# A change to a kernel

A Trainium2 kernel in raw Bass. Each change is traced through the code before it is run; then its result is given, and at the end why.

## The inputs

From the reference program:

~~~python
D_MODEL = 1024
BATCH = 1
SEQ = 512
DEPTH = 2
N_MIXERS = 4
HEAD_DIM = 64
ROPE_THETA = 10000.0
NORM_EPS = 1e-6
PLE_DIM = 256
Q_BLOCK = 128
NEG_INF = -1e30
DIFF_HEADS = D_MODEL // (2 * HEAD_DIM)
DIFF_VDIM = 2 * HEAD_DIM
DIFF_IN = 4 * DIFF_HEADS * HEAD_DIM + DIFF_HEADS * DIFF_VDIM
DIFF_OUT = DIFF_HEADS * DIFF_VDIM
DIFF_LAMBDA_STD = 0.1
NSA_HEADS = D_MODEL // HEAD_DIM
NSA_GROUPS = 4
NSA_CMP_LEN = 32
NSA_CMP_STRIDE = 16
NSA_CMP_HIDDEN = 128
NSA_SLC_BLOCK = 64
NSA_TOPN = 16
NSA_N_LOCAL = 2
NSA_WINDOW = 512
NSA_Q_CHUNK = 16
NSA_FORCE_BONUS = 1e4
NSA_IN = NSA_HEADS * HEAD_DIM + 6 * NSA_GROUPS * HEAD_DIM + 3 * NSA_HEADS
NSA_OUT = NSA_HEADS * HEAD_DIM
MOBA_HEADS = D_MODEL // HEAD_DIM
MOBA_BLOCK = 256
MOBA_TOPK = 3
MOBA_Q_CHUNK = 8
MOBA_IN = 3 * MOBA_HEADS * HEAD_DIM
MOBA_OUT = MOBA_HEADS * HEAD_DIM
DIL_PATTERNS = ((128, 1), (512, 4), (2048, 16))
DIL_HEADS = 8
DIL_Q_BLOCK = 64
DIL_IN = len(DIL_PATTERNS) * 3 * DIL_HEADS * HEAD_DIM
~~~

The reference program's inputs, by name, type and shape:

~~~text
x: float32 [1, 512, 1024]
p: float32 [2, 1, 512, 256]
positions: int32 [1, 512]
norm_gains: float32 [2, 4, 1024]
ple_norm_g: float32 [2, 1024]
ple_gate_w: float32 [2, 1024, 1024]
ple_proj_w: float32 [2, 256, 1024]
ffn_w_up: float32 [2, 1024, 5632]
ffn_conv_w: float32 [2, 3, 5632]
ffn_conv_b: float32 [2, 5632]
ffn_w_down: float32 [2, 2816, 1024]
diff_w_in: float32 [1, 1024, 3072]
diff_w_out: float32 [1, 1024, 1024]
diff_lam_q1: float32 [1, 64]
diff_lam_k1: float32 [1, 64]
diff_lam_q2: float32 [1, 64]
diff_lam_k2: float32 [1, 64]
diff_subln_g: float32 [1, 128]
nsa_w_in: float32 [1, 1024, 2608]
nsa_w_out: float32 [1, 1024, 1024]
nsa_ck_pos: float32 [1, 32, 64]
nsa_ck_w1: float32 [1, 32, 64, 128]
nsa_ck_w2: float32 [1, 128, 64]
nsa_cv_pos: float32 [1, 32, 64]
nsa_cv_w1: float32 [1, 32, 64, 128]
nsa_cv_w2: float32 [1, 128, 64]
moba_w_in: float32 [0, 1024, 3072]
moba_w_out: float32 [0, 1024, 1024]
dil_w_in: float32 [0, 1024, 4608]
dil_w_out: float32 [0, 512, 1024]
~~~

## The kernel

This version passes the check below. Parts that the changes do not touch are left out, as marked.

~~~python
from contextlib import ExitStack, contextmanager
import math
import numpy as np
import concourse.bass as bass
import concourse.mybir as mybir
F32 = mybir.dt.float32
F32R = mybir.dt.float32r
BF16 = mybir.dt.bfloat16
I32 = mybir.dt.int32
ALU = mybir.AluOpType
ACT = mybir.ActivationFunctionType
AX = mybir.AxisListType
P = 128
SEQ = 512
D = 1024
TT = SEQ // P
KT = D // P
HEAD = 64
HALF = D // 2
# ... lines 20 to 24 left out
NEWTON = 3
DIFF_HEADS = D // (2 * HEAD)
LAMBDA_INIT = 0.8 - 0.6 * math.exp(-0.3 * 0)
GROUPS = 4
GHEADS = D // HEAD // GROUPS
# ... lines 30 to 38 left out
RING = 4
RAW = 2
PLAN, _at = {}, 0
for _name, _n in (("v", 8), ("qk", 2 * DIFF_HEADS), ("out0", 8), ("up0", 2 * FT), ("down0", FT),
                  ("gate0a", 4), ("ple0", 2), ("gate0b", 4),
                  ("cmp", GROUPS), ("branch", 1), ("group", 4 * GROUPS), ("out1", 8), ("up1", 2 * FT),
                  ("down1", FT), ("gate1a", 4), ("ple1", 2), ("gate1b", 4)):
    PLAN[_name] = _at
    _at += _n
UNITS = _at
# ... lines 49 to 53 left out
PI_2 = float(np.float32(TWO_PI - PI_1))
PI_3 = float(np.float32(TWO_PI - PI_1 - PI_2))
ROUND = 1.5 * 2.0 ** 23
PI_MAX = float(np.nextafter(np.float32(math.pi), np.float32(0)))
# ... lines 58 to 63 left out
    def link(self, ins):
        self.step(ins)
        self.engine.wait_ge(self.sem, self.base + self.n)
    def wait(self, last):
        self.engine.wait_ge(self.sem, self.base + self.n - last)
    @contextmanager
    def loop(self, start, end, per):
        before = self.base + self.n
        with self.engine.Fori(start, end) as i:
            self.base, self.n = before + per * (i - start), 0
            yield i
            assert self.n == per, (self.n, per)
        self.base, self.n = before + per * (end - start), 0
def trunk(nc, x_in, w_in, const_in, gain_in, conv_in, subln_in, lam_in, pos_in, pT_in, w1_in,
          cpos_in, w2_in, out):
    ctx = ExitStack()
    with ctx:
        def sb(name, shape, dt=F32, on=ctx):
            return on.enter_context(nc.sbuf_tensor(name, shape, dt))
        x = sb("x", [P, TT, D])
        nT_hi = sb("nT_hi", [P, KT, SEQ], F32R)
        nT_lo = sb("nT_lo", [P, KT, SEQ], F32R)
        w_raw = [sb(f"w_raw{i}", [P, D]) for i in range(RAW)]
        w_hi = [sb(f"w_hi{i}", [P, D], F32R) for i in range(RING)]
        w_lo = [sb(f"w_lo{i}", [P, D], F32R) for i in range(RING)]
        cosT = sb("cosT", [P, SEQ])
        sinT = sb("sinT", [P, SEQ])
        g_pre = sb("g_pre", [P, D])
        g_post = sb("g_post", [P, D])
        xn = sb("xn", [P, D])
        ident = sb("ident", [P, P])
        ident_b = sb("ident_b", [P, P], BF16)
        causal_b = sb("causal_b", [P, P], BF16)
        conv = sb("conv", [P, 4 * 2 * FT])
# ... lines 98 to 103 stand in the diff
        subg = sb("subg", [P, 1])
        neg_lam = sb("neg_lam", [P, 1])
        lam = sb("lam", [P, 4])
        junk = sb("junk", [P, D], BF16)
        y0 = sb("y0", [P, TT, HALF])
        nm = sb("nm", [P, TT, 2])
        sums = sb("sums", [P, 2, TT, 2])
        st1 = sb("st1", [P, 4])
        osum = sb("osum", [P, 3, TT])
        coef = sb("coef", [P, 2, TT])
        st2 = sb("st2", [P, 2, TT, 2])
        cst = sb("cst", [P, 3, TT * GHEADS])
        def overlay(*parts):
            with ExitStack() as on:
                return [sb(*part, on=on) for part in parts]
        const, pos_i, ang, turn, xn0, red, lam_v, lam_p = overlay(
            ("const", [P, C_ALL], F32), ("pos_i", [P, SEQ], I32), ("ang", [P, SEQ], F32),
            ("turn", [P, SEQ], F32), ("xn0", [P, TT, D], F32), ("red", [P, SEQ], F32), ("lam_v", [P, 4, HEAD], F32), ("lam_p", [P, 2, HEAD], F32))
        (V, oT0_hi, oT0_lo, qT0, qT1, kT0, kT1, sh, t1, t2, q_sh, q_t1, pr, amix, pT, o_raw, o_nrm, o_sq) = overlay(
            ("V", [P, TT, D], F32), ("oT0_hi", [P, KT, SEQ], F32R), ("oT0_lo", [P, KT, SEQ], F32R),
            ("qT0", [P, SEQ], F32), ("qT1", [P, SEQ], F32), ("kT0", [P, SEQ], F32), ("kT1", [P, SEQ], F32),
            ("sh", [P, SEQ], F32), ("t1", [P, SEQ], F32), ("t2", [P, SEQ], F32),
            ("q_sh", [P, SEQ], F32), ("q_t1", [P, SEQ], F32),
            ("pr", [P, 2, 2, SEQ], F32), ("amix", [P, 2, SEQ], F32), ("pT", [P, 2, SEQ], F32),
            ("o_raw", [P, TT, P], F32), ("o_nrm", [P, TT, P], F32), ("o_sq", [P, TT, P], F32))
        qT, kT = [qT0, qT1], [kT0, kT1]
        hT_hi, hT_lo = overlay(("hT_hi", [P, FT, SEQ], F32R), ("hT_lo", [P, FT, SEQ], F32R))
        pe_raw, pe_hi, pe_lo, sg = overlay(
            ("pe_raw", [P, 2, SEQ], F32), ("pe_hi", [P, 2, SEQ], F32R), ("pe_lo", [P, 2, SEQ], F32R),
            ("sg", [P, TT, HALF], F32))
        keep1 = [("oT1_hi", [P, KT, SEQ], F32R), ("oT1_lo", [P, KT, SEQ], F32R),
                 ("kcmp", [P, GROUPS, N_PAD], F32), ("kc", [P, GROUPS, 2, N_PAD], F32R), ("Vblk", [P, GROUPS, GHEADS * HEAD], F32),
                 ("gates", [P, TT, 3 * D // HEAD], F32)]
        (oT1_hi, oT1_lo, kcmp, kc, Vblk, gates, w1k, w1v, KR, VR, hid_k, hid_v, w2, cbias, gT, ksh, kt1) = overlay(
            *keep1, ("w1k", [P, CMP_LEN // 2, CMP_HIDDEN], F32), ("w1v", [P, CMP_LEN // 2, CMP_HIDDEN], F32),
            ("KR", [P, CMP_STRIDE // 2, GROUPS + 1, N_PAD], F32), ("VR", [P, CMP_STRIDE // 2, GROUPS + 1, N_PAD], F32),
            ("hid_k", [P, GROUPS, N_PAD], F32), ("hid_v", [P, GROUPS, N_PAD], F32),
            ("w2", [P, 2, HEAD], F32), ("cbias", [P, 2], F32), ("gT", [P, SEQ], F32),
            ("ksh", [HEAD, SEQ], F32), ("kt1", [HEAD, SEQ], F32))
        (_, _, _, _, _, _, cm, Vg, vT, Kh, Kl, Q0, Q1, Q2, Q3, gp, gpT, sc, pc, pcT, oc,
         og) = overlay(
            *[("again_" + n, s, d) for n, s, d in keep1],
            ("cm", [P, 2, TT * N_PAD], F32),
            ("Vg", [P, TT, P + HEAD], F32), ("vT", [P, SEQ], F32),
            ("Kh", [P, 2, SEQ], F32R), ("Kl", [P, 2, SEQ], F32R),
            ("Q0", [P, SEQ], F32R), ("Q1", [P, SEQ], F32R), ("Q2", [P, SEQ], F32R), ("Q3", [P, SEQ], F32R),
            ("gp", [P, 2, 2, SEQ], F32), ("gpT", [P, 2, 2, SEQ], F32),
            ("sc", [P, TT, GHEADS, N_PAD], F32), ("pc", [P, TT, GHEADS, N_PAD], F32),
            ("pcT", [P, TT, P], F32), ("oc", [P, TT, GHEADS, HEAD], F32),
            ("og", [P, TT, P], F32))
        Q = [Q0, Q1, Q2, Q3]
        gsh, gt1 = xn[:, 0:SEQ], xn[:, SEQ:2 * SEQ]
        opair = y0
        banks_a = ctx.enter_context(nc.psum_tensor("banks_a", [P, 4, 512], F32))
        banks_b = ctx.enter_context(nc.psum_tensor("banks_b", [P, 4, 512], F32))
        A, B = [banks_a[:, n, :] for n in range(4)], [banks_b[:, n, :] for n in range(4)]
        names = """
# ... lines 161 to 167 stand in the diff
        aff_done gateconv_done conv_done gelu_done h_done hhi_done hlo_done
        ple_in pehi_done pelo_done sig_done xhalf_done
        cmpw_in kr_done shifted_done gsig_done gatesT_done hid_done gelc_done kv_done kvc_done kchi_done kclo_done pad_ready cm_in
        groupkv_done ghi_done glo_done gkx_done vT_done vTt_done vg_done
        csc_done cexp_in cexp_done cp_done cpT_done cpTc_done coc_done oc_done
        gscores_done gnegmax_done gprobs_done gT_done gpTa_done gpTv_done gpv_done
        oread_done opair_done goT_done goThi_done goTlo_done
        out_done chain_act chain_dve chain_pool
        """.split()
        S = {n: ctx.enter_context(nc.semaphore(n)) for n in names}
        block = ctx.enter_context(nc.Block())
        def tok(t):
            return slice(t * P, (t + 1) * P)
        def side(m):
            return slice(m * HEAD, (m + 1) * HEAD)
        def by_token(cols, odd):
            return cols.rearrange("p (n j o) -> p o j n", j=CMP_STRIDE // 2, o=2)[:, odd, :, :]
        def xT_banks(q, t):
            return ((A[0], A[1]), (A[2], A[3]), (B[0], B[1]), (B[2], B[3]))[t] if q == 0 else (B[0], B[1])
        def normed(q, t):
            return xn0[:, t, :] if q == 0 else xn[:, :]
        @block.sync
        def _(sp):
            for t in range(TT):
                sp.dma_start(x[:, t, :], x_in[:, t, :]).then_inc(S[f"x_in{t}"], 16)
                if t < RAW:
                    sp.dma_start(w_raw[t][:, :], w_in[t, :, :]).then_inc(S[f"w_in{t}"], 16)
            with sp.Fori(1, UNITS // RAW) as i:
# ... lines 196 to 199 left out
            for u in range(UNITS // RAW * RAW, UNITS):
                sp.wait_ge(S["w_lo_done"], u + 1 - RAW)
                sp.dma_start(w_raw[u % RAW][:, :], w_in[u, :, :]).then_inc(S[f"w_in{u % RAW}"], 16)
            for t in range(TT):
                sp.wait_ge(S["x_updated"], 4 * (3 * LAYERS - 1) + t + 1)
# ... lines 205 to 207 left out
        def _(pool):
# ... lines 209 to 212 left out
            def low(k, slot, u1):
                pool.wait_ge(S["w_hi_done"], u1)
                pool.tensor_tensor(w_lo[slot][:, :], w_raw[k % RAW][:, :], w_hi[slot][:, :].bitcast(F32),
                                   ALU.subtract).then_inc(S["w_lo_done"], 1)
            def lows(start, end):
                whole = (end - start) // RING
                with pool.Fori(0, whole) as i:
                    for k in range(RING):
                        low(start + k, (start + k) % RING, start + i * RING + (k + 1))
                for u in range(start + whole * RING, end):
                    low(u, u % RING, u + 1)
            def o_normed(h):
                pool.wait_ge(S["ovar_done"], h + 1)
                v, e, y = osum[:, 0, :], osum[:, 1, :], osum[:, 2, :]
                link(pool.tensor_tensor(v, v, coef[:, 0, :], ALU.mult))
                for n in range(NEWTON):
                    link(pool.tensor_tensor(e, y, y, ALU.mult))
                    link(pool.tensor_tensor(e, e, v, ALU.mult))
                    link(pool.tensor_tensor(e, e, coef[:, 1, :], ALU.add))
                    last = pool.tensor_tensor(y, y, e, ALU.mult)
                    if n < NEWTON - 1:
                        link(last)
                last.then_inc(S["orinv_done"], 1)
                pool.wait_ge(S["orinv_done"], h + 1)
                pool.wait_ge(S["oraw_done"], h + 1)
                pool.tensor_tensor(o_nrm[:, :, :], o_raw[:, :, :], y.unsqueeze(2).broadcast_to([P, TT, P]),
                                   ALU.mult).then_inc(S["onrm_done"], 1)
            def query_rope(h, p):
                pool.wait_ge(S["qhalf_done"], h - 1)
                link(pool.tensor_tensor(q_sh[:, :], q_sh[:, :], sinT[:, :], ALU.mult))
                pool.tensor_tensor(qT[p][:, :], q_t1[:, :], q_sh[:, :], ALU.add).then_inc(S["qrope_done"], 1)
            ahead = PLAN["qk"] + RING + 4
            lows(0, ahead)
            with chain.loop(0, (DIFF_HEADS - 2) // 2, 2 * (4 * NEWTON + 1)) as i:
                for p in range(2):
                    u = ahead + 2 * p
                    low(u, u % RING, u + 4 * i + 1)
                    query_rope(2 * i + (p + 2), p)
                    o_normed(2 * i + p)
# ... lines 252 to 258 stand in the diff
            link = chain.link
            def signal(ins, name, value):
                ins.then_inc(S[name], 1)
                act.wait_ge(S[name], value)
            def w_high(u, i=0, per=0):
                if u >= UNITS:
                    return
                if u >= RING:
                    act.wait_ge(S["units_done"], u + 1 - RING + per * i)
                act.wait_ge(S[f"w_in{u % RAW}"], 16 * (u // RAW + 1) + 16 * (per // RAW) * i)
                act.activation(w_hi[u % RING][:, :], w_raw[u % RAW][:, :], ACT.Copy).then_inc(S["w_hi_done"], 1)
            def square(src, accum):
# ... lines 271 to 277 stand in the diff
                link(square(x[:, t, 0:HALF], ss[:, 2, t:t + 1]))
                link(act.activation(ss[:, 0, t:t + 1], ss[:, 2, t:t + 1], ACT.Identity, bias=eps[:, :]))
            def stats(q, t):
                act.wait_ge(S["x_updated"], 4 * (q - 1) + t + 1)
                link(square(x[:, t, HALF:D], ss[:, 1, t:t + 1]))
                root(q, t)
            def input_stats(t):
                act.wait_ge(S[f"x_in{t}"], 16)
                link(square(x[:, t, :], ss[:, 1, t:t + 1]))
                root(0, t)
            def nT_high(q, t):
                for b, bank in enumerate(xT_banks(q, t)):
                    act.wait_ge(S["xT_done"], 8 * q + 2 * t + b + 1)
                    signal(act.activation(nT_hi[:, 4 * b:4 * b + 4, tok(t)],
                                          bank.rearrange("p (k n) -> p k n", k=4), ACT.Copy),
                           "nhi_done", 8 * q + 2 * t + b + 1)
            def gains(q, r):
                if q:
                    act.wait_ge(S["nlo_done"], 8 * q)
                act.dma_start(g_pre[:, :], gain_in[GAINS * (q // 3) + 2 * (q % 3), :, :]).then_inc(S["gain_in"], 16)
                if r is not None:
                    act.dma_start(g_post[:, :], gain_in[GAINS * (r // 2) + 1 + 2 * (r % 2), :, :])\
                        .then_inc(S["gpost_in"], 16)
            def output_norm(r, phase, name, n, q, asked=0):
                U = PLAN[name]
                for k in range(asked, n // 2):
                    w_high(U + k + RING)
                act.wait_ge(S["units_done"], U + n // 2)
                for t in range(TT):
                    signal(square(B[t], yss[:, 0, t:t + 1]), "ysq_done", 4 * r + t + 1)
                    link(act.activation(yst[:, 0, t:t + 1], yss[:, 0, t:t + 1], ACT.Identity, bias=eps[:, :]))
                root_table()
                for k in range(n // 2, n - 4):
                    w_high(U + k + RING)
                def y_stats(t):
# ... lines 313 to 316 left out
                    link(square(A[t], yss[:, 1, t:t + 1]))
                    signal(act.activation(yst[:, 1, t:t + 1], yss[:, 1, t:t + 1], ACT.Sqrt, bias=yst[:, 0, t:t + 1]),
                           "ystd_done", 4 * r + t + 1)
                def x_stats(t):
                    act.wait_ge(S["xfirst_done"], 4 * r + t + 1)
                    first_stats(t)
                    stats(q, t)
# ... lines 324 to 339 left out
            def mlp(layer, name):
                U = PLAN[name]
                def pair(i, p, peeled):
# ... lines 343 to 352 left out
                    w_high(U + RING + 2 * p, i, RING)
# ... lines 354 to 357 left out
                    w_high(U + RING + 2 * p + 1, i, RING)
# ... lines 359 to 364 left out
                    for p in range(2):
                        pair(i, p, False)
            def embed(layer, q, phase):
                Ua, Up, Ub = (PLAN[f"gate{layer}a"], PLAN[f"ple{layer}"], PLAN[f"gate{layer}b"])
                act.wait_ge(S["units_done"], Ua)
                act.dma_start(pe_raw[:, :, :], pT_in[layer, :, :, :]).then_inc(S["ple_in"], 16)
                act.wait_ge(S["ple_in"], 16 * (layer + 1))
                signal(act.activation(pe_hi[:, :, :], pe_raw[:, :, :], ACT.Copy), "pehi_done", layer + 1)
                for k in range(4):
                    w_high(Ua + k + RING)
                def sigmoid(half, t, bank):
                    signal(act.activation(sg[:, t, :], bank[t][:, :], ACT.Sigmoid), "sig_done",
                           8 * layer + 4 * half + t + 1)
                for t in range(TT):
                    sigmoid(0, t, A)
                for k in range(2):
                    w_high(Up + k + RING)
                def second(t):
                    if t < TT - 1:
                        act.wait_ge(S["tile_done"], 3 * phase + t + 1)
                    else:
                        act.wait_ge(S["units_done"], Ub + 4)
                    act.wait_ge(S["xhalf_done"], 4 * layer + t + 1)
                    sigmoid(1, t, B)
                if layer == LAYERS - 1:
                    for t in range(TT):
                        second(t)
                    return
# ... lines 393 to 411 stand in the diff
            act.dma_start(const[:, :], const_in).then_inc(S["consts_in"], 16)
            gains(0, 0)
            act.wait_ge(S["consts_ready"], 2)
            root_table()
            input_stats(0)
            w_high(0)
            input_stats(1)
            nT_high(0, 0)
            w_high(1)
            input_stats(2)
            nT_high(0, 1)
            input_stats(3)
            nT_high(0, 2)
            nT_high(0, 3)
            w_high(2)
            w_high(3)
            act.wait_ge(S["consts_ready"], 5)
            act.dma_start(pos_i[:, :], pos_in).then_inc(S["pos_in"], 16)
            act.dma_start(lam_v[:, :, :], lam_in).then_inc(S["lamv_in"], 16)
            act.dma_start(subg[:, :], subln_in).then_inc(S["sub_in"], 16)
            act.dma_start(conv[:, :], conv_in[0, :, :]).then_inc(S["conv_in"], 16)
            UV = PLAN["v"] + RING
            w_high(UV)
            w_high(UV + 1)
            act.wait_ge(S["rope_in"], 1)
            signal(act.activation(sinT[:, :], red[:, :], ACT.Sin, scale=const[:, C_SIGN:C_SIGN + 1]), "rope_tab", 1)
            act.wait_ge(S["rope_in"], 2)
            signal(act.activation(cosT[:, :], turn[:, :], ACT.Sin), "rope_tab", 2)
# ... lines 440 to 489 left out
            UH = PLAN["qk"] + RING
# ... lines 491 to 494 left out
            with chain.loop(0, (DIFF_HEADS - 4) // 2, 2) as i:
                for p in range(2):
                    head(2 * i + (p + 1), (p + 1) % 2, i=i, per=4, u=UH + 5 + 2 * p)
            for h in range(DIFF_HEADS - 3, DIFF_HEADS):
                head(h, h % 2, keys=h < DIFF_HEADS - 1, queries=h < DIFF_HEADS - 2, u=UH + 3 + 2 * h)
            o_out(DIFF_HEADS - 1)
            w_high(PLAN["out0"] + RING)
            oT_high(DIFF_HEADS - 1)
# ... lines 503 to 514 left out
            for g in range(GROUPS):
                w_high(PLAN["cmp"] + RING + g)
# ... lines 517 to 519 left out
            w_high(PLAN["cmp"] + RING + GROUPS)
            act.wait_ge(S["units_done"], PLAN["branch"] + 1)
# ... lines 522 to 529 left out
            link(act.activation(gates[:, :, :], A[3].rearrange("p (t n) -> p t n", t=TT)[:, :, 0:3 * D // HEAD],
# ... lines 531 to 546 left out
            def group(g, first, i=0, u=0, per=0):
# ... lines 548 to 594 left out
                act.wait_ge(S["units_done"], PLAN["group"] + 4 * g + 4)
# ... lines 596 to 603 left out
                gexps(*seq[1])
                for n, (h, k) in enumerate(seq):
                    gp_turned(h, k)
                    if n + 2 < len(seq):
                        gexps(*seq[n + 2])
                    if n == 1:
                        w_high(u + 3, i, per)
            UG = PLAN["group"] + RING
            group(0, True, u=UG)
            with chain.loop(1, GROUPS, 1) as g:
                group(g, False, i=g, u=UG, per=4)
            w_high(PLAN["out1"] + RING)
            for m in range(2):
                goT_high(2 * GROUPS - 2 + m, m)
            output_norm(2, 3, "out1", 8, 4, asked=1)
            gains(5, 3)
            mlp(1, "up1")
            output_norm(3, 4, "down1", FT, 5)
            embed(1, None, 5)
        @block.vector
        def _(dve):
            chain = Chain(dve, S["chain_dve"])
            link = chain.link
            def signal(ins, name, value):
                ins.then_inc(S[name], 1)
                dve.wait_ge(S[name], value)
            def prepare(q, t):
                if t == 0:
# ... lines 632 to 639 stand in the diff
                                             ALU.mult, ALU.mult).then_inc(S["xn_done"], 1)
            def nT_low(q, t):
                for b, bank in enumerate(xT_banks(q, t)):
                    dve.wait_ge(S["nhi_done"], 8 * q + 2 * t + b + 1)
                    signal(dve.tensor_tensor(nT_lo[:, 4 * b:4 * b + 4, tok(t)],
                                             bank.rearrange("p (k n) -> p k n", k=4),
                                             nT_hi[:, 4 * b:4 * b + 4, tok(t)].bitcast(F32), ALU.subtract),
                           "nlo_done", 8 * q + 2 * t + b + 1)
            def output_norm(r, phase, name, n, q):
                U = PLAN[name]
                dve.wait_ge(S["gpost_in"], 16 * (r + 1))
                for t in range(TT):
                    dve.wait_ge(S["ysq_done"], 4 * r + t + 1)
                    signal(dve.tensor_tensor(y0[:, t, :], B[t], g_post[:, 0:HALF], ALU.mult), "y0_done", 4 * r + t + 1)
                def update(t):
                    dve.wait_ge(S["ystd_done"], 4 * r + t + 1)
                    link(dve.reciprocal(yst[:, 2, t:t + 1], yst[:, 1, t:t + 1]))
                    scale = yst[:, 2, t:t + 1]
                    dve.scalar_tensor_tensor(x[:, t, 0:HALF], y0[:, t, :], scale, x[:, t, 0:HALF], ALU.mult, ALU.add)\
                        .then_inc(S["xfirst_done"], 1)
                    link(dve.scalar_tensor_tensor(A[t], A[t], scale, g_post[:, HALF:D], ALU.mult, ALU.mult))
# ... lines 661 to 675 stand in the diff
                s_, a_, b_ = tmp
                chain.step(dve.tensor_tensor(a_, bank[rows, :], cosT[rows, :], ALU.mult))
                link(dve.stream_shuffle(s_, bank[rows, :], [(n + 16) % 32 for n in range(32)]))
                link(dve.scalar_tensor_tensor(b_, s_, scale, sinT[rows, :], ALU.mult, ALU.mult))
                signal(dve.scalar_tensor_tensor(dst, a_, scale, b_, ALU.mult, ALU.add), name, value)
            def rope_in_bank(bank, name, value, tmp, scale):
                t_, s_ = tmp
                link(dve.scalar_tensor_tensor(t_, bank, scale, sinT[:, :], ALU.mult, ALU.mult))
                chain.step(dve.scalar_tensor_tensor(bank, bank, scale, cosT[:, :], ALU.mult, ALU.mult))
                link(dve.stream_shuffle(s_, t_, [(n + 16) % 32 for n in range(32)]))
                signal(dve.tensor_tensor(bank, bank, s_, ALU.subtract), name, value)
            def mlp(layer, name):
                def pair(i, p):
                    j = 2 * i + p
                    def taps(v, dst, bank):
                        f = j + v * FT
                        dve.wait_ge(S["aff_done"], 2 * FT * layer + 2 * j + v + 1)
                        link(dve.scalar_tensor_tensor(dst[:, 1:SEQ], bank[:, 0:SEQ - 1], conv[:, bass.ds(4 * f + 1, 1)],
                                                      dst[:, 1:SEQ], ALU.mult, ALU.add))
                        last = dve.scalar_tensor_tensor(dst[:, 2:SEQ], bank[:, 0:SEQ - 2], conv[:, bass.ds(4 * f, 1)],
                                                        dst[:, 2:SEQ], ALU.mult, ALU.add)
                        signal(last, ("gateconv_done", "conv_done")[v], FT * layer + j + 1)
                    taps(0, y0[:, p, :], A[2 * p])
                    taps(1, y0[:, 2 + p, :], A[2 * p + 1])
                    dve.wait_ge(S["gelu_done"], FT * layer + j + 1)
                    signal(dve.tensor_tensor(y0[:, 2 + p, :], y0[:, 2 + p, :], y0[:, p, :], ALU.mult), "h_done",
                           FT * layer + j + 1)
                    dve.wait_ge(S["hhi_done"], FT * layer + j + 1)
                    signal(dve.tensor_tensor(hT_lo[:, bass.ds(j, 1), :].rearrange("p a n -> p (a n)"), y0[:, 2 + p, :],
                                             hT_hi[:, bass.ds(j, 1), :].rearrange("p a n -> p (a n)").bitcast(F32),
                                             ALU.subtract), "hlo_done", FT * layer + j + 1)
                dve.wait_ge(S["conv_in"], 16 * (layer + 1))
                with chain.loop(0, FT // 2, 4) as i:
                    for p in range(2):
                        pair(i, p)
            def embed(layer, q, phase):
                Up = PLAN[f"ple{layer}"]
                dve.wait_ge(S["pehi_done"], layer + 1)
                signal(dve.tensor_tensor(pe_lo[:, :, :], pe_raw[:, :, :], pe_hi[:, :, :].bitcast(F32), ALU.subtract),
                       "pelo_done", layer + 1)
                dve.wait_ge(S["units_done"], Up + 1)
                for t in range(TT):
                    dve.wait_ge(S["sig_done"], 8 * layer + t + 1)
                    link(dve.tensor_tensor(sg[:, t, :], sg[:, t, :], B[t][:, :], ALU.mult))
                    signal(dve.tensor_tensor(x[:, t, 0:HALF], x[:, t, 0:HALF], sg[:, t, :], ALU.add), "xhalf_done",
                           4 * layer + t + 1)
                dve.wait_ge(S["units_done"], Up + 2)
                def second(t):
                    dve.wait_ge(S["sig_done"], 8 * layer + 4 + t + 1)
# ... lines 725 to 735 stand in the diff
            dve.tensor_copy(ident[:, :], const[:, C_IDENT:C_IDENT + P]).then_inc(S["consts_ready"], 1)
            dve.tensor_copy(ident_b[:, :], const[:, C_IDENT:C_IDENT + P]).then_inc(S["consts_ready"], 1)
            dve.tensor_copy(causal_b[:, :], const[:, C_CAUSAL:C_CAUSAL + P]).then_inc(S["consts_ready"], 1)
            dve.wait_ge(S["consts_ready"], 5)
            for t in range(TT):
                prepare(0, t)
                if t:
                    nT_low(0, t - 1)
            nT_low(0, 3)
            dve.wait_ge(S["pos_in"], 16)
            link(dve.tensor_copy(ang[:, :], pos_i[:, :]))
            link(dve.tensor_scalar(ang[:, :], ang[:, :], const[:, C_INV:C_INV + 1], None, ALU.mult))
            for n, (r, shift) in enumerate(((red, 0.0), (turn, 0.25))):
                k = cosT
                link(dve.tensor_scalar(k[:, :], ang[:, :], 1.0 / TWO_PI, shift, ALU.mult, ALU.add))
                link(dve.tensor_scalar(k[:, :], k[:, :], ROUND, None, ALU.add))
                link(dve.tensor_scalar(k[:, :], k[:, :], ROUND, None, ALU.subtract))
                link(dve.scalar_tensor_tensor(r[:, :], k[:, :], -PI_1, ang[:, :], ALU.mult, ALU.add))
                link(dve.scalar_tensor_tensor(r[:, :], k[:, :], -PI_2, r[:, :], ALU.mult, ALU.add))
                link(dve.scalar_tensor_tensor(r[:, :], k[:, :], -PI_3, r[:, :], ALU.mult, ALU.add))
                link(dve.tensor_scalar(r[:, :], r[:, :], shift * TWO_PI, None, ALU.add))
                signal(dve.tensor_scalar(r[:, :], r[:, :], PI_MAX, -PI_MAX, ALU.min, ALU.max), "rope_in", n + 1)
            dve.wait_ge(S["lamv_in"], 16)
            dve.wait_ge(S["sub_in"], 16)
            for n in range(2):
                link(dve.tensor_tensor(lam_p[:, n, :], lam_v[:, 2 * n, :], lam_v[:, 2 * n + 1, :], ALU.mult))
            signal(dve.tensor_reduce(lam[:, 0:2], lam_p[:, :, :], AX.X, ALU.add), "lam_sum", 1)
            dve.wait_ge(S["lam_exp"], 1)
            link(dve.tensor_tensor(neg_lam[:, :], lam[:, 3:4], lam[:, 2:3], ALU.subtract))
            link(dve.tensor_scalar(neg_lam[:, :], neg_lam[:, :], -LAMBDA_INIT, None, ALU.add))
            signal(dve.tensor_scalar(subg[:, :], subg[:, :], 1.0 - LAMBDA_INIT, None, ALU.mult), "lam_ready", 1)
            dve.wait_ge(S["rope_tab"], 2)
            for half in range(2):
                dve.wait_ge(S["units_done"], PLAN["v"] + 4 * (half + 1))
                for t in range(TT):
                    signal(dve.tensor_copy(V[:, t, half * HALF:(half + 1) * HALF], (A, B)[half][t][:, :]), "v_done",
# ... lines 772 to 777 left out
            def mix(h, p, qt):
# ... lines 779 to 781 left out
                link(dve.reciprocal(st1[:, 1:2], st1[:, 0:1]))
# ... lines 783 to 786 left out
                signal(dve.scalar_tensor_tensor(amix[:, qt % 2, 0:n], pr[:, qt % 2, 1, 0:n], st1[:, 2:3],
                                                pr[:, qt % 2, 0, 0:n], ALU.mult, ALU.add),
                       "mix_done", 4 * h + qt + 1)
            def o_variance(h, p):
                dve.wait_ge(S["oraw_done"], h + 1)
                chain.step(dve.tensor_reduce(osum[:, 0, :], o_sq[:, :, :], AX.X, ALU.add))
                link(dve.tensor_scalar(osum[:, 1, :], sums[:, p, :, 0], 1e-30, None, ALU.max))
                link(dve.scalar_tensor_tensor(osum[:, 1, :], osum[:, 1, :], EPS, osum[:, 1, :], ALU.mult, ALU.mult))
                link(dve.scalar_tensor_tensor(osum[:, 0, :], osum[:, 0, :], 1.0 / P, osum[:, 1, :], ALU.mult,
                                              ALU.add))
                y = osum[:, 2, :].bitcast(I32)
                link(dve.tensor_scalar(y, osum[:, 0, :].bitcast(I32), 1, None, ALU.arith_shift_right))
                signal(dve.tensor_scalar(y, y, -1.0, float(0x5F3759DF), ALU.mult, ALU.add), "ovar_done", h + 1)
# ... lines 800 to 805 left out
            def query_half(h):
                dve.wait_ge(S["units_done"], PLAN["qk"] + 2 * h + 1)
# ... lines 808 to 810 left out
            def head_rope(h, p, k):
                dve.wait_ge(S["units_done"], PLAN["qk"] + 2 * h + k + 1)
# ... lines 813 to 835 left out
            with chain.loop(0, (DIFF_HEADS - 4) // 2, 2 * (12 + 3 + 1 + 5)) as i:
                for p in range(2):
                    head(2 * i + (p + 1), (p + 1) % 2)
            for h in range(DIFF_HEADS - 3, DIFF_HEADS):
                head(h, h % 2, keys=h < DIFF_HEADS - 1, queries=h < DIFF_HEADS - 2)
            o_variance(DIFF_HEADS - 1, 1)
            oT_low(DIFF_HEADS - 1)
# ... lines 843 to 846 left out
            for g in range(GROUPS):
                dve.wait_ge(S["units_done"], PLAN["cmp"] + g + 1)
# ... lines 849 to 866 left out
            def group(g, first):
                def step(h, k):
                    return 16 * g + 4 * h + k
                U = PLAN["group"]
# ... lines 871 to 880 left out
                def weights_of_branches(h):
                    link(dve.tensor_scalar(st2[:, 0, :, :], sums[:, h % 2, :, :], 1e-30, None, ALU.max))
                    link(dve.reciprocal(st2[:, 1, :, :], st2[:, 0, :, :]))
# ... lines 884 to 892 left out
                def add_branches(h):
                    link(dve.tensor_tensor(og[:, :, 0:HEAD], og[:, :, 0:HEAD], og[:, :, HEAD:P], ALU.add))
                    dst = opair[:, h // 2, :].rearrange("p (t n) -> p t n", t=TT)
                    signal(dve.tensor_tensor(dst[:, :, HEAD * (h % 2):HEAD * (h % 2) + HEAD], og[:, :, 0:HEAD],
                                             oc[:, :, h, :], ALU.add), "opair_done", 4 * g + h + 1)
                for n in range(3):
# ... lines 899 to 909 left out
                    if n == 1 and first:
# ... lines 911 to 914 left out
                        link(dve.tensor_scalar(cm[:, 1, :], cm[:, 0, :], -MASKED, MASKED, ALU.mult, ALU.add))
# ... lines 916 to 920 left out
                for m in range(2):
                    ts_ = slice(2 * m, 2 * m + 2)
                    both = A[m].rearrange("p (t h b n) -> p t h b n", t=2, h=GHEADS, b=2)
                    for b, other in ((1, over_heads(cm[:, 1, :])[:, ts_]), (0, sc[:, ts_, :, :])):
                        link(dve.tensor_tensor(sc[:, ts_, :, :], both[:, :, :, b, :], other, ALU.add))
# ... lines 926 to 934 left out
                link(dve.tensor_reduce(cst[:, 1, :], pc[:, :, :, :].rearrange(flat), AX.X, ALU.add))
                link(dve.tensor_scalar(cst[:, 1, :], cst[:, 1, :], 1e-30, None, ALU.max))
                link(dve.reciprocal(cst[:, 2, :], cst[:, 1, :]))
# ... lines 938 to 976 left out
        def _(pe):
# ... lines 978 to 981 left out
            def transposes(q, t):
                if q and t:
                    pe.wait_ge(S["nlo_done"], 8 * q + 2 * t)
                for b, bank in enumerate(xT_banks(q, t)):
                    pe.wait_ge(S["xn_done"], 8 * q + 2 * t + b + 1)
                    for k in range(4):
                        m = transpose(bank[:, k * P:(k + 1) * P], normed(q, t)[:, (4 * b + k) * P:(4 * b + k + 1) * P])
                    m.then_inc(S["xT_done"], 1)
# ... lines 990 to 999 left out
            def tokens(bank, slot, c, lhs_hi, lhs_lo, kk, t, n_k):
                for pas in range(3):
                    w = (w_hi, w_lo, w_hi)[pas][slot]
                    a = (lhs_hi, lhs_hi, lhs_lo)[pas]
                    m = pe.matmul(bank[:, :], a[:, kk, tok(t)], w[:, c * HALF:(c + 1) * HALF],
# ... lines 1005 to 1012 left out
            def of_tiles(U, n, tiles, banks, lhs_hi, lhs_lo, n_k):
                for c in range(2):
                    kk = 2 * n + c - (n_k if 2 * n >= n_k else 0)
                    for t in tiles:
                        m = tokens(banks[t], (U + n) % RING, c, lhs_hi, lhs_lo, kk, t, n_k)
# ... lines 1018 to 1032 left out
            def cross(U, q, part):
                pe.wait_ge(S["nlo_done"], 8 * q + 4)
# ... lines 1035 to 1044 left out
                pe.wait_ge(S["nlo_done"], 8 * q + 8)
                for n in range(4):
                    part(n, 1).then_inc(S["units_done"], 1)
            def feature_part(U):
                return lambda n, m: features(A[n], (U + n) % RING, nT_hi, nT_lo, cols=slice(256 * m, 256 * m + 256))
# ... lines 1050 to 1060 left out
            def mlp(layer, name, q):
                U = PLAN[name]
                feature_start(U, q)
                with pe.Fori(1, FT // 2) as i:
                    for p in range(2):
                        pe.wait_ge(S["conv_done"], FT * layer + 2 * i + (p - 1))
                        for v in range(2):
                            weights(U + (2 * p + v + 1) + 4 * i)
                            features(A[2 * p + v], (U + 2 * p + v) % RING, nT_hi, nT_lo).then_inc(S["units_done"], 1)
            def down(layer, name, q, r):
                def hidden(n):
                    pe.wait_ge(S["hlo_done"], FT * layer + min(2 * n + 2, FT))
                output(PLAN[name], FT, q, hT_hi, hT_lo, FT, r, hidden)
            def embed(layer, q, after_q):
                Ua, Up, Ub = PLAN[f"gate{layer}a"], PLAN[f"ple{layer}"], PLAN[f"gate{layer}b"]
                cross(Ua, after_q, lambda n, m: of_tiles(Ua, n, (2 * m, 2 * m + 1), A, nT_hi, nT_lo, KT))
                pe.wait_ge(S["pelo_done"], layer + 1)
                for half, banks in enumerate((B, A)):
                    weights(Up + half + 1)
                    for t in range(TT):
                        if half:
                            pe.wait_ge(S["sig_done"], 8 * layer + t + 1)
                        for c in range(2):
                            m = tokens(banks[t], (Up + half) % RING, c, pe_hi, pe_lo, c, t, 2)
# ... lines 1085 to 1094 left out
            for t in range(TT + 1):
                if t < TT:
                    transposes(0, t)
                if t:
                    pe.wait_ge(S["nlo_done"], 2 * t)
                    if t == 1:
                        weights(PLAN["v"] + 2)
                    for n in range(2):
                        m = of_tiles(PLAN["v"], n, (t - 1,), A, nT_hi, nT_lo, KT)
                        if t == TT:
                            m.then_inc(S["units_done"], 1)
            by_unit(PLAN["v"], range(2, 4), A, nT_hi, nT_lo, KT)
            by_unit(PLAN["v"], range(4, 8), B, nT_hi, nT_lo, KT)
            def project(h, part, p):
                k = part // 3
                if part % 3 == 0:
                    pe.wait_ge(S["w_lo_done"], PLAN["qk"] + 2 * h + k + 1)
                    if not (isinstance(h, int) and h == 0):
                        pe.wait_ge(S[("qrope_done", "krope_done")[k]], h)
                m = features(A[k], (PLAN["qk"] + 2 * p + k) % RING, nT_hi, nT_lo, part % 3)
# ... lines 1115 to 1186 left out
            with pe.Fori(0, (DIFF_HEADS - 4) // 2) as i:
                for p in range(2):
                    head(2 * i + (p + 1), (p + 1) % 2)
            for h in range(DIFF_HEADS - 3, DIFF_HEADS):
                head(h, h % 2, keys=h < DIFF_HEADS - 1, queries=h < DIFF_HEADS - 2)
            def last_head(n):
                if n == 2:
                    turn_o(DIFF_HEADS - 1)
                if n == 3:
                    pe.wait_ge(S["oTlo_done"], DIFF_HEADS)
            output(PLAN["out0"], 8, 1, oT0_hi, oT0_lo, KT, 0, last_head)
# ... lines 1198 to 1200 left out
            feature_start(PLAN["cmp"], 3)
            U = PLAN["branch"]
            weights(U + 1)
            features(B[2], U % RING, nT_hi, nT_lo).then_inc(S["units_done"], 1)
# ... lines 1205 to 1231 left out
            def group(g, first):
# ... lines 1233 to 1304 left out
                U = PLAN["group"]
                seq = [(h, k) for h in range(GHEADS) for k in range(TT)]
                for n in range(3):
                    weights(4 * g + (U + n + 1))
                    features(B[n], (U + n) % RING, nT_hi, nT_lo).then_inc(S["units_done"], 1)
# ... lines 1310 to 1320 left out
                for part in range(2):
                    features(A[2], (U + 3) % RING, nT_hi, nT_lo, part)
                gscores(*seq[0])
                features(A[2], (U + 3) % RING, nT_hi, nT_lo, 2).then_inc(S["units_done"], 1)
# ... lines 1325 to 1347 left out
            output(PLAN["out1"], 8, 4, oT1_hi, oT1_lo, KT, 2, last_pairs)
# ... lines 1349 to 1351 left out
def by_features(w):
    k, n = w.shape
    return w.reshape(k // P, P, n // P, P).transpose(2, 1, 0, 3).reshape(n // P, P, D)
def by_tokens(w):
    k = w.shape[0]
    return w.reshape(k // (2 * P), 2, P, 2, HALF).transpose(3, 0, 2, 1, 4).reshape(-1, P, D)
# ... lines 1358 to 1360 left out
def pack(i):
    H = 2 * DIFF_HEADS * HEAD
# ... lines 1363 to 1365 left out
    units.append(np.stack([q, k], 1).reshape(-1, P, D))
    nw = i["nsa_w_in"][0]
    kv = GROUPS * HEAD
    at = D + kv * np.arange(7)
# ... lines 1370 to 1373 left out
    for layer in range(LAYERS):
        if layer == 1:
            units += [by_features(pair("kc", "vc", g)) for g in range(GROUPS)]
            wide = np.zeros((D, P), np.float32)
            wide[:, :3 * D // HEAD] = nw[:, at[6]:]
            units.append(by_features(wide))
            nq = by_features(rotary(nw[:, :D]))
# ... lines 1381 to 1384 left out
        units.append(np.stack([up[:FT], up[FT:]], 1).reshape(-1, P, D))
# ... lines 1386 to 1402 left out
def kernel(**inputs):
# ... lines 1404 to 1407 left out
    gains = np.concatenate([i["norm_gains"], i["ple_norm_g"][:, None]], 1).reshape(LAYERS * GAINS, 1, D)
    taps = np.concatenate([i["ffn_conv_w"], i["ffn_conv_b"][:, None]], 1)
    arrays = {
        "x": i["x"].reshape(TT, P, D).transpose(1, 0, 2),
        "w": pack(i),
        "const": constants(),
        "gains": np.broadcast_to(gains, (LAYERS * GAINS, P, D)),
# ... lines 1415 to 1432 left out
    out = nc.dram_tensor("out", (P, TT, D), F32, kind="ExternalOutput").ap()
    trunk(nc, *args, out)
    got = run(nc, [feeds], core_ids=[0]).results[0]["out"]
    return got.transpose(1, 0, 2).reshape(1, SEQ, D)
~~~

## The check

Each version is built for the chip and then run in the instruction-level simulator with its race detector on. The run must end, and the outputs must be finite and agree with the reference within bounds. A version can fail by a data race, a semaphore race, a deadlock, NaN or inf, wrong values, a read of memory that it has not written, or a refusal by the build. The simulator fills memory that was never written with NaN and refuses most reads of bytes that still belong to an earlier tile. The race detector takes semaphore waits and drains, with what follows from them, as order. Queue order serves between TensorE's matmuls and transposes, except in the row-tile case below; on another engine it does not order a compute instruction's write after an earlier compute instruction's read, whatever the distance. It also counts as data races, when nothing orders them, two engines on one PSUM bank and 32-partition quadrant, reads included; two matmuls from different row tiles of one tiling mode into one bank and quadrant; and two Pool instructions in which different Q7 cores both read or both write the same 16 partitions, the cores being counted from each operand's start partition. A wait on an engine's compute instruction covers its earlier compute instructions. Most reads of SBUF or PSUM bytes last written under another tensor's name are refused, padding included.

## Change 1, to the kernel above

~~~diff
--- before.py
+++ after.py
@@ -98,6 +98,7 @@
         eps = sb("eps", [P, 1])
         ss = sb("ss", [P, 3, TT])
         std = sb("std", [P, TT + 1])
+        newton = sb("newton", [P, 3, TT])
         rinv = sb("rinv", [P, TT])
         yss = sb("yss", [P, 2, TT])
         yst = sb("yst", [P, 3, TT])
@@ -161,7 +162,7 @@
         x_in0 x_in1 x_in2 x_in3 consts_in gain_in gpost_in conv_in lamv_in pos_in sub_in
         w_in0 w_in1 w_hi_done w_lo_done units_done tile_done
         consts_ready rope_in rope_tab lam_sum lam_exp lam_ready
-        std_done xn_done xT_done nhi_done nlo_done x_updated
+        std_done xn_done ss_done guess_done rinv_done xT_done nhi_done nlo_done x_updated
         ysq_done y0_done ystd_done xfirst_done v_done
         qhalf_done qrope_done krope_done scores_done negmax_done probs_done mix_done mixT_done ovar_done orinv_done pT_done pv_done
         oraw_done onrm_done oT_done oThi_done oTlo_done
@@ -252,7 +253,26 @@
                     low(u + 1, (u + 1) % RING, u + 4 * i + 2)
             o_normed(DIFF_HEADS - 2)
             o_normed(DIFF_HEADS - 1)
-            lows(ahead + 2 * (DIFF_HEADS - 2), UNITS)
+            U = PLAN["cmp"]
+            lows(ahead + 2 * (DIFF_HEADS - 2), U)
+            def inverse_root(t):
+                pool.wait_ge(S["guess_done"], t + 1)
+                v, y, e = newton[:, 0, t:t + 1], newton[:, 1, t:t + 1], newton[:, 2, t:t + 1]
+                link(pool.tensor_scalar(v, v, -0.5, None, ALU.mult))
+                for n in range(NEWTON):
+                    link(pool.tensor_tensor(e, y, y, ALU.mult))
+                    link(pool.tensor_scalar(e, e, v, 1.5, ALU.mult, ALU.add))
+                    if n < NEWTON - 1:
+                        link(pool.tensor_tensor(y, y, e, ALU.mult))
+                pool.tensor_tensor(rinv[:, t:t + 1], y, e, ALU.mult).then_inc(S["rinv_done"], 1)
+            inverse_root(0)
+            inverse_root(1)
+            low(U, U % RING, U + 1)
+            inverse_root(2)
+            low(U + 1, (U + 1) % RING, U + 2)
+            low(U + 2, (U + 2) % RING, U + 3)
+            inverse_root(3)
+            lows(U + 3, UNITS)
         @block.scalar
         def _(act):
             chain = Chain(act, S["chain_act"])
@@ -271,7 +291,7 @@
                 return act.activation(junk[:, 0:src.shape[-1]], src, ACT.Square, scale=D ** -0.5, accum_out=accum)
             def root(q, t):
                 signal(act.activation(std[:, t:t + 1], ss[:, 1, t:t + 1], ACT.Sqrt, bias=ss[:, 0, t:t + 1]), "std_done",
-                       4 * q + t + 1)
+                       4 * (q - (q > 3)) + t + 1)
             def root_table():
                 act.activation(std[:, TT:TT + 1], eps[:, :], ACT.Sqrt)
             def first_stats(t):
@@ -393,19 +413,22 @@
                 for t in range(TT):
                     act.wait_ge(S["xhalf_done"], 4 * layer + t + 1)
                     first_stats(t)
+                def last_stats(t):
+                    act.wait_ge(S["x_updated"], 4 * (q - 1) + t + 1)
+                    signal(square(x[:, t, HALF:D], ss[:, 1, t:t + 1]), "ss_done", t + 1)
                 second(0)
-                stats(q, 0)
+                last_stats(0)
                 second(1)
                 nT_high(q, 0)
-                stats(q, 1)
+                last_stats(1)
                 second(2)
                 w_high(Ub + 4)
                 nT_high(q, 1)
-                stats(q, 2)
+                last_stats(2)
                 w_high(Ub + 5)
                 second(3)
                 w_high(Ub + 6)
-                stats(q, 3)
+                last_stats(3)
                 nT_high(q, 2)
                 w_high(Ub + 7)
                 nT_high(q, 3)
@@ -632,8 +655,11 @@
                     dve.wait_ge(S["gain_in"], 16 * (q + 1))
                 elif q:
                     dve.wait_ge(S["xT_done"], 8 * q + 2 * t)
-                dve.wait_ge(S["std_done"], 4 * q + t + 1)
-                link(dve.reciprocal(rinv[:, t:t + 1], std[:, t:t + 1]))
+                if q == 3:
+                    dve.wait_ge(S["rinv_done"], t + 1)
+                else:
+                    dve.wait_ge(S["std_done"], 4 * (q - (q > 3)) + t + 1)
+                    link(dve.reciprocal(rinv[:, t:t + 1], std[:, t:t + 1]))
                 for half in range(2):
                     cols = slice(HALF * half, HALF * half + HALF)
                     dve.scalar_tensor_tensor(normed(q, t)[:, cols], x[:, t, cols], rinv[:, t:t + 1], g_pre[:, cols],
@@ -661,15 +687,14 @@
                     signal(dve.tensor_tensor(x[:, t, HALF:D], x[:, t, HALF:D], A[t], ALU.add), "x_updated",
                            4 * phase + t + 1)
                 turns(q, update)
-            def turns(q, update):
-                update(0)
-                prepare(q, 0)
-                for t in range(1, TT - 1):
+            def turns(q, update, guess=None):
+                for t in range(TT):
                     update(t)
-                    nT_low(q, t - 1)
+                    if guess:
+                        guess(t)
+                    if 0 < t < TT - 1:
+                        nT_low(q, t - 1)
                     prepare(q, t)
-                update(TT - 1)
-                prepare(q, TT - 1)
                 nT_low(q, TT - 2)
                 nT_low(q, TT - 1)
             def rope(bank, dst, name, value, rows=slice(0, P), tmp=None, scale=1.0):
@@ -725,11 +750,17 @@
                     link(dve.tensor_tensor(A[t], sg[:, t, :], A[t], ALU.mult))
                     signal(dve.tensor_tensor(x[:, t, HALF:D], x[:, t, HALF:D], A[t], ALU.add), "x_updated",
                            4 * phase + t + 1)
+                def guess(t):
+                    dve.wait_ge(S["ss_done"], t + 1)
+                    link(dve.tensor_tensor(newton[:, 0, t:t + 1], ss[:, 1, t:t + 1], ss[:, 0, t:t + 1], ALU.add))
+                    y = newton[:, 1, t:t + 1].bitcast(I32)
+                    link(dve.tensor_scalar(y, newton[:, 0, t:t + 1].bitcast(I32), 1, None, ALU.arith_shift_right))
+                    signal(dve.tensor_scalar(y, y, -1.0, float(0x5F3759DF), ALU.mult, ALU.add), "guess_done", t + 1)
                 if layer == LAYERS - 1:
                     for t in range(TT):
                         second(t)
                     return
-                turns(q, second)
+                turns(q, second, guess)
             dve.memset(eps[:, :], EPS).then_inc(S["consts_ready"], 1)
             dve.memset(ss[:, 0, :], EPS).then_inc(S["consts_ready"], 1)
             dve.wait_ge(S["consts_in"], 16)
~~~

### Trace

1. The hunks in order:
- `newton` is `[P, 3, TT]` F32, 48 bytes per partition.
- Semaphores `ss_done`, `guess_done`, `rinv_done` are added.
- Pool: `lows` now stops at `U = PLAN["cmp"]`. Then come `inverse_root(0..3)`, interleaved with `low(U)`, `low(U+1)`, `low(U+2)`, and a tail `lows(U + 3, UNITS)`.
- ACT `root`: the `std_done` value becomes `4 * (q - (q > 3)) + t + 1`.
- ACT `embed`: `stats` becomes `last_stats`, which signals `ss_done` and runs no Sqrt.
- DVE `prepare`: for q = 3 it waits for `rinv_done` and skips the reciprocal.
- DVE `turns` is one loop with an optional `guess`.
- DVE `embed` gains `guess` and passes it.

2. Space and names. Growth is 48 bytes plus any padding. The full total cannot be formed because FT, N_PAD and C_ALL are not printed. Three semaphores join a list that, with its one unprinted stretch, is below the 256 on the core, of which some are reserved. Neither suggests a refusal.

3. Does `turns` keep its order? With t=0: update, prepare. With t=1: update(1), nT_low(0), prepare(1). With t=2: update(2), nT_low(1), prepare(2). With t=3: update(3), prepare(3), then nT_low(2), nT_low(3). The removed body gives the same list, so calls without `guess` are unchanged.

4. `std_done` counts. Roots run for q = 0, 1, 2 (values 1 to 12), then q = 4, 5. For q = 4, t = 0 the value is 4*3+1 = 13, the next increment; q = 5 ends at 20. DVE waits with the same formula. Only `embed(0, ...)` serves q = 3, since `output_norm` takes 4 and 5 afterwards. In `embed(1, None, 5)` both engines return before using q. The counts agree.

5. Arithmetic. ss row 0 holds the first half's part of the mean square plus EPS and row 1 the second half's. `guess` adds them, as the Sqrt with bias did. y starts as 0x5F3759DF minus the shifted bits, with the operators `o_variance` already uses. Pool sets v = -0.5v, e = y*y, e = e*v + 1.5, y = y*e. For n = 0 and 1 y is rewritten; for n = 2 the product goes to `rinv`. That is three Newton steps from an error of a few percent, so nearly fp32 accuracy. The sign is right, and v is halved once per t because each t has its own column.

6. Are the Pool steps ordered? Every instruction before the final product is linked, so each waits for its own completion on `chain_pool`. The final one carries `rinv_done`, which fires only when all eight cores finish. All operands start at partition 0, so each core keeps its own 16 partitions. The operands are SBUF fp32; `v` is a `[P, 1]` scalar. The Trainium skill's GPSIMD page bars PSUM, and none is touched. The Pool `chain` has left its loop with base back to a number, as the `o_normed` calls after the loop already rely on.

7. `newton` and `ss` across engines. ACT's `square` writes `ss[:, 1, t]` and signals `ss_done`; `first_stats` wrote row 0 earlier on ACT and was linked. DVE waits for t+1 and then reads. Row 0 of newton is linked before the shift reads it, the shift is linked before the subtraction, and `guess_done` sits on the last. Pool waits for t+1 before rewriting v. No column is reused later. Could ACT rewrite `ss` for q = 4 while DVE still reads it? `first_stats` there waits for `xfirst_done` 4*2+t+1, incremented by DVE long after the linked add. Ordered.

8. `rinv` across engines. Is Pool's write ordered after DVE's q = 2 reads of the column? `guess_done` is a later DVE completion and covers earlier ones. DVE reads it only after `rinv_done` t+1. The q = 4 reciprocal on DVE follows those waits, and the q = 3 reads are covered by later linked DVE work.

9. What did the removed `std_done` wait carry for q = 3? It ordered DVE's `xn_done`, and hence PE's transposes into B[0], after ACT's `second(0)` reading B[0]. Now `last_stats(0)` follows `second(0)` on ACT, and the chain ss_done 1, guess_done 1, rinv_done 1, xn_done 25 carries it. B[1] is read by `second(1)`, which followed the old root as well; its guard is in PE lines left out, and this change does not weaken it. ACT's reads of x also precede `ss_done`.

10. Deadlock, t = 0. Before `inverse_root(0)` Pool lowers all units up to Ub+3. ACT issued `w_high(Ub+2)` and `w_high(Ub+3)` as `Up + k + RING` before `second(0)`. `last_stats(0)` needs `x_updated` from update(0). Then guess(0), inverse_root(0), prepare(0), transposes(3,0), nT_high(3,0). No wait points forward.

11. t = 1. guess(1) needs ss_done 2, and `last_stats(1)` follows nT_high(3,0), whose inputs come from step 10. guess(1) now stands before nT_low(0), but nothing ahead of `last_stats(1)` needs nlo. inverse_root(1) follows directly, then `low(U)` waits for w_hi of Ub+4. ACT issues that after second(2), which needs sg progress but no rinv 3. Its raw slot needs w_lo_done Ub+3, already reached.

12. t = 2. `last_stats(2)` follows nT_high(3,1). That needs transposes(3,1), hence nlo_done 26 from nT_low(0) and xn from prepare(1), both at t = 1. inverse_root(2) stands behind low(U), already satisfiable. `w_high(Ub+5)` follows last_stats(2) and needs w_lo_done Ub+4, reached.

13. t = 3. ACT runs second(3), `w_high(Ub+6)`, last_stats(3). Ub+6 needs w_lo_done Ub+5, which is low(U), issued after inverse_root(1). Pool's low(U+1) and low(U+2) need Ub+5 and Ub+6, both ahead of last_stats(3). Then inverse_root(3) needs guess(3), with update(3) after prepare(2), which rinv 3 releases. `w_high(Ub+7)` follows nT_high(3,2), and its slot needs low(U+1), behind inverse_root(2) only. nT_high(3,3) needs rinv 4, whose predecessors are all met.

14. Could PE's `cross` want w_lo of a cmp unit before transposes(3,2)? Lines 1035 to 1044 are left out. w_lo of U, U+1 and U+2 need only rinv up to 3 and ACT work before nT_high(3,2). U+3 already needed Ub+7, after nT_high(3,2), and inverse_root(3) needs no later PE work. Either placement has no cycle.

15. The tail `lows(U + 3, UNITS)` uses w_hi_done U+4 first. Slots advance by whole RINGs, and every unit from U to U+3 is lowered once, so w_lo_done stays consecutive.

16. Forecast: no fault is found. The riskiest new access is DVE reading Pool's `rinv` in `prepare(3, t)`, closed by `dve.wait_ge(S["rinv_done"], t + 1)`. The residual risk is the Pool ordering against unseen PE lines and the Pool `tensor_scalar` form. A pass is expected.

Verdict before the run: it passes the check (chance of passing: 87 in 100).

### Result

The version passed the check.

## Why change 1 passed

A near version deadlocked:

~~~text
DeadlockException: Deadlock detected!
simulate(): machine quiescent with 48 timeline(s) still parked — deadlock:
  core 0 I-10852: parked on SemWait { wait: SyncWait { sync_type: semaphore, id: 114, ant_name: Some("w_lo_done"), wait_mode: sem_ge_reg, wait_value: None, wait_reg: Some("SP_tmp_63") }, receive_overhead_ns: 0 }
  core 0 I-2512: parked on SemWait { wait: SyncWait { sync_type: semaphore, id: 123, ant_name: Some("std_done"), wait_mode: sem_ge_imm, wait_value: Some(17), wait_reg: None }, receive_overhead_ns: 4 }
[cut]
~~~

From that version to this one:

~~~diff
--- before.py
+++ after.py
@@ -292,5 +292,5 @@
             def root(q, t):
                 signal(act.activation(std[:, t:t + 1], ss[:, 1, t:t + 1], ACT.Sqrt, bias=ss[:, 0, t:t + 1]), "std_done",
-                       4 * q + t + 1)
+                       4 * (q - (q > 3)) + t + 1)
             def root_table():
                 act.activation(std[:, TT:TT + 1], eps[:, :], ACT.Sqrt)
@@ -659,5 +659,5 @@
                     dve.wait_ge(S["rinv_done"], t + 1)
                 else:
-                    dve.wait_ge(S["std_done"], 4 * q + t + 1)
+                    dve.wait_ge(S["std_done"], 4 * (q - (q > 3)) + t + 1)
                     link(dve.reciprocal(rinv[:, t:t + 1], std[:, t:t + 1]))
                 for half in range(2):
~~~

`embed` for layer 0 no longer calls `root`. Its `last_stats` signals `ss_done`, so q = 3 adds nothing to `std_done`. The most fragile place is the count after that gap. Roots at q = 0, 1, 2 make 12 increments. The next, at q = 4 and t = 0, makes 13. Both sides use `4 * (q - (q > 3)) + t + 1`, which gives 13 there and 20 at q = 5, t = 3, the total of the increments made.

The near version kept `4 * q + t + 1`. At q = 4, t = 0 that is 17, the value in the message: `std_done`, `wait_value: Some(17)`. ACT's `signal` increments to 13 and then waits for 17. DVE's `prepare(4, 0)` asks for 17 as well. The message does not say which engine I-2512 is on. No later root can run, so the count stays at 13. The `w_lo_done` wait through an SP register is likely a consequence, as the weight stream stops behind the stalled engines.

The deciding rule comes from the code: a monotone `wait_ge` must not ask for more increments than can come before it. The new Pool path holds through `ss_done`, `guess_done` and `rinv_done`, each waited at t + 1.

The trace in hindsight. The forecast was right. Step 4 decided it: 12 increments, then 13 at q = 4, and 20 at the end. Step 2 is false in "with its one unprinted stretch": the semaphore list is fully printed, and holds 110 names. The other counts recompute, among them `xn_done` 25, `nlo_done` 26 and 48 bytes for `newton`. Steps 9 and 14 rested partly on PE lines left out; step 2 could not form the space total. The pass settles, for the simulator, the doubts of step 16 on PE ordering and on the Pool `tensor_scalar` form. A chip run is not run.

To carry over. When a change takes one phase's increments off a semaphore with cumulative targets, recount the increments and check every later wait and signal value on both engines against that count.
